# A change to a kernel

A Trainium2 kernel in raw Bass. Each change is traced through the code before it is run; then its result is given, and at the end why.

## The inputs

From the reference program:

~~~python
D_MODEL = 1024
BATCH = 1
SEQ = 256
DEPTH = 2
RMS_EPS = 1e-6
GLA_HEADS = 4
GLA_KEY_DIM = 64
GLA_VALUE_DIM = 128
GLA_GATE_RANK = 16
GLA_GATE_NORMALIZER = 16.0
GLA_CHUNK = 64
LRU_WIDTH = 512
LRU_BLOCKS = 8
LRU_CONV_WIDTH = 4
LRU_C = 8.0
DIL_PATTERNS = ((128, 1), (512, 4), (2048, 16))
N_PATTERNS = 3
DIL_HEADS = 4
DIL_HEAD_DIM = 128
ATTN_BLOCK = 128
ROPE_THETA = 500000.0
ROPE_DIMS = DIL_HEAD_DIM // 4
N_BRANCHES = 3
BRANCH_WIDTH = 512
N_EXPERTS = 16
N_GROUPS = 4
EXPERTS_PER_GROUP = N_EXPERTS // N_GROUPS
TOPK_GROUPS = 1
TOP_K = 2
EXPERT_FF = 512
MOE_BLOCK = 256
IN_SPLITS = (GLA_HEADS * GLA_KEY_DIM, GLA_HEADS * GLA_KEY_DIM, GLA_HEADS * GLA_VALUE_DIM,
             GLA_HEADS * GLA_VALUE_DIM, GLA_GATE_RANK, LRU_WIDTH, LRU_WIDTH,
             3 * N_PATTERNS * DIL_HEADS * DIL_HEAD_DIM, N_BRANCHES * D_MODEL)
IN_COLS = sum(IN_SPLITS)
kernel_name = 'hybrid_gla_rglru_dilated_moe'
~~~

The reference program's inputs, by name, type and shape:

~~~text
x: float32 [1, 256, 1024]
positions: int32 [1, 256]
norm1_gain: float32 [2, 1024]
w_in: float32 [2, 1024, 10256]
gla_gate_up: float32 [2, 16, 256]
gla_gate_bias: float32 [2, 256]
gla_out_gain: float32 [2, 128]
lru_conv_w: float32 [2, 4, 512]
lru_conv_b: float32 [2, 512]
lru_w_a: float32 [2, 8, 64, 64]
lru_b_a: float32 [2, 512]
lru_w_x: float32 [2, 8, 64, 64]
lru_b_x: float32 [2, 512]
lru_lambda: float32 [2, 512]
q_norm_gain: float32 [2, 128]
k_norm_gain: float32 [2, 128]
w_branch: float32 [2, 3, 512, 1024]
w_out: float32 [2, 1024, 1024]
norm2_gain: float32 [2, 1024]
router_w: float32 [1024, 16]
router_b: float32 [16]
w_gate: float32 [2, 16, 1024, 512]
w_up: float32 [2, 16, 1024, 512]
w_down: float32 [2, 16, 512, 1024]
~~~

## The kernel

This version passes the check below. Parts that the changes do not touch are left out, as marked.

~~~python
from contextlib import ExitStack
import numpy as np
import concourse.bass as bass
from concourse import mybir
F32 = mybir.dt.float32
F32R = mybir.dt.float32r
I32 = mybir.dt.int32
ALU = mybir.AluOpType
ACT = mybir.ActivationFunctionType
AX = mybir.AxisListType
P = 128
D = 1024
T = 256
NT = T // P
DC = D // P
DEPTH = 2
EPS = 1e-6
HG, DK, DV, CH = 4, 64, 128, 64
RANK = 16
W = 512
WC = W // P
TAPS = 4
NPAT, NH, DH = 3, 4, 128
PATTERNS = ((128, 1), (512, 4), (2048, 16))
ROPE = 16
THETA = 500000.0
ASCALE = float(DH) ** -0.5
NE, NG, FF = 16, 4, 512
FC = FF // P
CAP = 64
PAIRS = NE // 2
NPASS = T // CAP
UNIT = 4096
BLK = 1024
RING = 6
MIX_RING = 4
BASE = 1
C_QK, C_VA, C_OG, C_LOW = 0, 512, 1024, 1536
C_XB = C_LOW + RANK
C_YB = C_XB + W
C_Q = C_YB + W
C_K = C_Q + NPAT * 512
C_V = C_K + NPAT * 512
C_G = C_V + NPAT * 512
TIME_MAJOR = {C_VA} | {a + 512 * p for a in (C_Q, C_K, C_V) for p in range(NPAT)}
MIXER_UNITS = ([("in", C_QK), ("in", C_VA), ("in", C_XB), ("in", C_YB), ("in", C_OG)]
# ... lines 47 to 53 left out
MIX_USES = [len(MIXER_UNITS[s:: MIX_RING]) if s < MIX_RING else 0 for s in range(RING)]
UNIT_JOBS = list(range(2, 16)) + [16, 19, 18, 20, 23, 22, 24, 25, 27, 29, 29]
SPLIT_UNITS = [k for k, (kind, _) in enumerate(MIXER_UNITS) if kind == "in"]
SPLIT_JOBS = [UNIT_JOBS[k] for k in SPLIT_UNITS]
SPLITS = len(SPLIT_UNITS)
QUARTERS = 4
QUARTER = UNIT // QUARTERS
GATE, UP, DOWN = (0, 1), (2, 3), (4, 5)
J_NORM1, J_QK, J_VA, J_XB, J_YB, J_OG, J_Q, J_K, J_V, J_G = 0, 2, 3, 4, 5, 6, 7, 10, 13, 16
GATE_JOBS = (("g", 0, 0), ("p", 0, 0), ("g", 0, 1), ("p", 0, 1),
             ("g", 1, 0), ("p", 1, 0), ("g", 1, 1), ("p", 1, 1),
             ("g", 2, 0), ("g", 2, 1), ("p", 2, 0), ("p", 2, 1))
J_OUT = J_G + len(GATE_JOBS)
J_NORM2 = J_OUT + NT
JOBS = J_NORM2 + NT
STEPS = NH * NT
def columns(widths):
    out, at = {}, 0
    for name, width in widths:
        out[name] = (at, at + width)
        at += width
    return out, at
CONST, NCONST = columns([
# ... lines 77 to 79 left out
PAR, NPAR = columns([
# ... lines 81 to 83 left out
def build(nc, x, positions, const, par, gain2, w_in, w_branch, w_out, w_gate, w_up, w_down, out):
    with ExitStack() as ctx:
        def sb(name, shape, dt=F32):
            return ctx.enter_context(nc.sbuf_tensor(name, shape, dt))
        class Signal:
            def __init__(self, name, per, base=0):
                self.sem = ctx.enter_context(nc.semaphore(name))
                self.per = per
                self.base = base
            def at(self, l, k):
                return l * self.per + k + self.base
        def sem(name):
            return ctx.enter_context(nc.semaphore(name))
        ring = sb("ring", [P, MIX_RING, UNIT])
        with nc.sbuf_tensor("w_hi", [P, QUARTERS, QUARTER], F32R) as w_hi, \
                nc.sbuf_tensor("w_lo", [P, QUARTERS, QUARTER], F32R) as w_lo:
            pass
        ring_down = sb("ring_down", [P, RING - MIX_RING, UNIT])
        arena = sb("arena", [P, 16 * BLK])
        hn = sb("hn", [P, NT * D])
        hT_hi = sb("hT_hi", [P, DC, T], F32R)
        hT_lo = sb("hT_lo", [P, DC, T], F32R)
        xs = sb("xs", [P, NT, D])
        cst = sb("cst", [P, NCONST])
        prm = sb("prm", [P, NPAR])
        g2 = sb("g2", [P, DC])
# ... lines 110 to 112 left out
        pairs_end = sb("pairs_end", [1, 1], I32)
        pos_i = sb("pos_i", [P, NT], I32)
        slotp = [ctx.enter_context(nc.psum_tensor(f"slot{i}", [P, 1024], F32)) for i in range(2)]
        M0 = ctx.enter_context(nc.psum_tensor("M0", [P, 1024], F32))
        M1 = ctx.enter_context(nc.psum_tensor("M1", [P, 1024], F32))
        def c(name):
            a, b = CONST[name]
            return cst[:, a:b]
        def q(name):
            a, b = PAR[name]
            return prm[:, a:b]
        def blk(i, n=1, off=0, width=None):
            a = i * BLK + off
            return arena[:, a:a + (width or n * BLK)]
        def h0(a, b):
            return hn[:, a:b]
        ident, ones = c("ident"), c("ones")
        eps, one = c("eps"), c("one")
        def slot_mem(slot):
            return ring[:, slot, :] if slot < MIX_RING else ring_down[:, slot - MIX_RING, :]
        hT = blk(0, 2).rearrange("p (c t) -> p c t", c=DC)
        diag = blk(2, width=NT * P)
        rope_tmp = blk(8, width=4 * P).rearrange("p (i r) -> p i r", i=4)
# ... lines 136 to 144 left out
        gsc, gsq = blk(14), blk(15)
# ... lines 146 to 165 left out
        def rt(i, n=NT * NE):
            return blk(5, off=32 * i, width=n)
        ss, sd, rinv = small[:, 0:2], small[:, 2:4], small[:, 4:6]
# ... lines 169 to 178 left out
        loaded = [sem(f"loaded{s}") for s in range(RING)]
        consts_in, x_in, x_out = sem("consts_in"), sem("x_in"), sem("x_out")
        par_in, gain2_in = sem("par_in"), sem("gain2_in")
        setup_step, setup_act, rope_ready = sem("setup_step"), sem("setup_act"), sem("rope_ready")
        pairs_known = sem("pairs_known")
        job_done = Signal("job_done", JOBS)
# ... lines 185 to 189 left out
        rms_sq, rms_sd, diag_ready = (Signal(n, 2 * NT) for n in ("rms_sq", "rms_sd", "diag_ready"))
# ... lines 191 to 210 left out
        sel_ready, sel_hot, xg_ps, xg_sb = sem("sel_ready"), sem("sel_hot"), sem("xg_ps"), sem("xg_sb")
        gate_ps, gu_ps, silu_ready, h_ready = sem("gate_ps"), sem("gu_ps"), sem("silu_ready"), sem("h_ready")
        hT_ps, hT_sb, selT_ps, selT_sb = sem("hT_ps"), sem("hT_sb"), sem("selT_ps"), sem("selT_sb")
        y_ps, y_sb, mix_ps = sem("y_ps"), sem("y_sb"), sem("mix_ps")
        x_add = [sem(f"x_add{t}") for t in range(NT)]
        slot_done = (gate_ps, gate_ps, gu_ps, gu_ps, y_ps, y_ps)
        block = ctx.enter_context(nc.Block())
        settled = sem("settled")
        def settle(eng):
            eng.sem_inc(settled, 1)
        def uses(slot, l, start, k):
            return l * MIX_USES[slot] + start + k
        def quarter_of(weights, m, qt):
            if MIXER_UNITS[SPLIT_UNITS[m]][1] in TIME_MAJOR:
                return weights[:, qt * QUARTER:(qt + 1) * QUARTER]
            return weights.rearrange("p (c n) -> p c n", c=DC)[:, :, qt * P:(qt + 1) * P]
        def quarter_part(part, m, qt):
            a = part[:, qt, :]
            return a if MIXER_UNITS[SPLIT_UNITS[m]][1] in TIME_MAJOR else a.rearrange("p (c n) -> p c n", c=DC)
        @block.sync
        def _(sp):
            sp.dma_start(pos_i[:, :], positions.rearrange("b (t p) -> p (b t)", p=P),
                         allow_slow_non_contiguous=True).then_inc(consts_in, 16)
            sp.dma_start(cst[:, :], const).then_inc(consts_in, 16)
            sp.dma_start(xs[:, :, :], x.rearrange("b (t p) d -> p (b t) d", p=P)).then_inc(x_in, 16)
            sp.dma_start(prm[:, :], par[0]).then_inc(par_in, 16)
            sp.dma_start(g2[:, :], gain2[0]).then_inc(gain2_in, 16)
            with sp.Fori(0, DEPTH) as l:
                sp.wait_ge(pairs_known, l + 1)
                settle(sp)
                start = sp.value_load(pairs_end[0:1, 0:1], min_val=0, max_val=DEPTH * NPASS * PAIRS)
                def unit_used(k):
                    if k in SPLIT_UNITS:
                        sp.wait_ge(lo_ready.sem, lo_ready.at(l, QUARTERS * (SPLIT_UNITS.index(k) + 1)))
                    else:
                        sp.wait_ge(job_done.sem, job_done.at(l, UNIT_JOBS[k] + 1))
                def mixer_unit(k):
                    slot = k % MIX_RING
                    kind, at = MIXER_UNITS[k]
                    if k < MIX_RING:
                        sp.wait_ge(slot_done[slot], start + BASE)
                    else:
                        unit_used(k - MIX_RING)
                    settle(sp)
                    dst = ring[:, slot, :]
                    if kind == "in":
                        src = w_in[bass.ds(l, 1), :, at:at + 512].rearrange("o (c p) n -> p (o c) n", p=P)
                        dst = dst.rearrange("p (c n) -> p c n", c=DC)
                    elif kind == "branch":
                        src = w_branch[bass.ds(l, 1), at].rearrange("o (c p) n -> p (o c) n", p=P)
                        dst = dst.rearrange("p (c n) -> p c n", c=WC)
                    else:
                        src = w_out[bass.ds(l, 1), at * 512:(at + 1) * 512].rearrange("o (c p) n -> p (o c) n", p=P)
                        dst = dst.rearrange("p (c n) -> p c n", c=WC)
                    sp.dma_start(dst, src).then_inc(loaded[slot], 16)
                for k in range(len(MIXER_UNITS)):
                    mixer_unit(k)
                def expert_weights(slot, it):
                    w = (w_gate, w_up, w_down)[slot // 2]
                    e = 2 * (it % PAIRS) + slot % 2
                    rows = FC if slot in DOWN else DC
                    src = w[bass.ds(l, 1), bass.ds(e, 1)].rearrange("o e (c p) n -> p (o e c) n", p=P)
                    sp.dma_start(slot_mem(slot).rearrange("p (c n) -> p c n", c=rows), src)\
                        .then_inc(loaded[slot], 16)
                last_unit = [max(k for k in range(len(MIXER_UNITS)) if k % MIX_RING == slot) for slot in range(MIX_RING)]
                for slot in DOWN:
                    sp.wait_ge(job_done.sem, job_done.at(l, SPLIT_JOBS[-1] + 1))
                    settle(sp)
                    expert_weights(slot, start)
                for slot in sorted(range(MIX_RING), key=lambda slot: UNIT_JOBS[last_unit[slot]]):
                    unit_used(last_unit[slot])
                    settle(sp)
                    expert_weights(slot, start)
                def pair(it):
                    for slot in range(RING):
                        sp.wait_ge(slot_done[slot], it + BASE)
                        settle(sp)
                        expert_weights(slot, it)
                with sp.Fori(start + 1, start + PAIRS) as it:
                    pair(it)
                sp.wait_ge(job_done.sem, job_done.at(l, JOBS))
                settle(sp)
                nxt = (l + 1) % DEPTH
                sp.wait_ge(pairs_known, l + 2)
                sp.dma_start(prm[:, :], par[bass.ds(nxt, 1)].rearrange("o p n -> p (o n)")).then_inc(par_in, 16)
                settle(sp)
                end = sp.value_load(pairs_end[0:1, 0:1], min_val=0, max_val=DEPTH * NPASS * PAIRS)
                with sp.If(end > start + PAIRS):
                    with sp.Fori(start + PAIRS, end) as it:
                        pair(it)
                sp.wait_ge(x_add[NT - 1], end + BASE)
                sp.dma_start(g2[:, :], gain2[bass.ds(nxt, 1)].rearrange("o p n -> p (o n)")).then_inc(gain2_in, 16)
            sp.dma_start(out.rearrange("b (t p) d -> p (b t) d", p=P), xs[:, :, :]).then_inc(x_out, 16)
            sp.wait_ge(x_out, 16)
            sp.wait_ge(par_in, 16 * (DEPTH + 1))
            sp.wait_ge(gain2_in, 16 * (DEPTH + 1))
        @block.tensor
        def _(pe):
            mm = nc.tensor.matmul
# ... lines 310 to 312 left out
            with pe.Fori(0, DEPTH) as l:
# ... lines 314 to 316 left out
                for t in range(NT):
                    pe.wait_ge(x_add[t], start + BASE)
                pe.wait_ge(par_in, 16 * l + 16)
                def weights(k, rows):
                    slot = k % MIX_RING
                    pe.wait_ge(loaded[slot], 16 * uses(slot, l, start, k // MIX_RING + 1))
                    return ring[:, slot, :].rearrange("p (c n) -> p c n", c=rows)
                def taken_wait(j):
                    pe.wait_ge(taken[j % 2].sem, taken[j % 2].at(l, j // 2 + 1))
                def open_slot(j):
                    pe.wait_ge(taken[j % 2].sem, taken[j % 2].at(l, j // 2))
                    return slotp[j % 2]
                def transposes(j, n):
                    o = open_slot(j)
                    t = j - (J_NORM1, J_NORM2)[n]
                    pe.wait_ge(diag_ready.sem, diag_ready.at(l, NT * n + t + 1))
                    for cc in range(DC):
                        last = mm(o[:, cc * P:(cc + 1) * P], xs[:, t, cc * P:(cc + 1) * P],
                                  diag[:, t * P:(t + 1) * P], start=True, stop=True)
                    last.then_inc(job_done.sem, 1)
                PARTS = ((w_hi, hT_hi), (w_hi, hT_lo), (w_lo, hT_hi))
                def quarter_done(qt, last):
                    last.then_inc(quarter_used.sem if qt < QUARTERS - 1 else job_done.sem, 1)
                def channel_major(j, middle=None):
                    m = SPLIT_JOBS.index(j)
                    o = open_slot(j)
                    for qt in range(QUARTERS):
                        pe.wait_ge(lo_ready.sem, lo_ready.at(l, QUARTERS * m + qt + 1))
                        for cc in range(DC):
                            for i, (w, h) in enumerate(PARTS):
                                last = mm(o[:, qt * T:(qt + 1) * T], quarter_part(w, m, qt)[:, cc, :], h[:, cc, :],
                                          start=cc == i == 0, stop=cc == DC - 1 and i == 2)
                        quarter_done(qt, last)
                        if qt == 1 and middle:
                            middle()
                def time_major(j):
                    m = SPLIT_JOBS.index(j)
                    o = open_slot(j)
                    for qt in range(QUARTERS):
                        pe.wait_ge(lo_ready.sem, lo_ready.at(l, QUARTERS * m + qt + 1))
                        for t in range(NT):
                            for cc in range(2 * qt, 2 * qt + 2):
                                for i, (w, h) in enumerate(PARTS):
                                    last = mm(o[:, t * 512:(t + 1) * 512], h[:, cc, t * P:(t + 1) * P],
                                              w[:, qt, (cc % 2) * 512:(cc % 2 + 1) * 512],
                                              start=cc == i == 0, stop=cc == DC - 1 and i == 2)
                        quarter_done(qt, last)
                def branch_major(j, k, rhs, col0, middle=None):
                    wv = weights(k, WC)
                    o = open_slot(j)
                    for m in range(4):
                        for cc in range(WC):
                            last = mm(o[:, m * T:(m + 1) * T], wv[:, cc, col0 + m * P:col0 + (m + 1) * P],
                                      rhs[:, cc, :], start=cc == 0, stop=cc == WC - 1)
                        if m == 1 and middle:
                            middle()
                    last.then_inc(job_done.sem, 1)
# ... lines 374 to 393 left out
                def lru_gates(name, dst):
                    wv = q(name).rearrange("p (c n) -> p c n", c=WC)
                    for cc in range(WC):
                        last = mm(dst[:, cc * T:(cc + 1) * T], wv[:, cc, :], xcv[:, cc, :], start=True, stop=True)
                    last.then_inc(lru_ps.sem, 1)
# ... lines 399 to 486 left out
                def att_prob_transposes(s):
                    t = s % NT
                    pe.wait_ge(prob_ready.sem, prob_ready.at(l, s + 1))
                    if s >= 1:
                        pe.wait_ge(probT_sb.sem, probT_sb.at(l, s))
                    for i in range(NPAT * (t + 1)):
                        last = nc.tensor.transpose(M1[:, i * P:(i + 1) * P], prob[:, i * P:(i + 1) * P], ident)
                    last.then_inc(probT_ps.sem, 1)
                def att_out(s):
                    h, t = s // NT, s % NT
                    pe.wait_ge(probT_sb.sem, probT_sb.at(l, s + 1))
                    pe.wait_ge(sc_sb.sem, sc_sb.at(l, min(s + 2, STEPS)))
                    n = NPAT * (t + 1)
                    for i in range(n):
                        p, kt = i // (t + 1), i % (t + 1)
                        last = mm(M0[:, 896:1024], v_att[p][:, kt * 512 + h * P:kt * 512 + (h + 1) * P],
                                  probT[:, i * P:(i + 1) * P], start=i == 0, stop=i == n - 1, skip_group_check=True)
                    last.then_inc(ao_ps.sem, 1)
# ... lines 505 to 524 left out
                for t in range(NT):
                    o = open_slot(J_OUT + t)
                    for first in (0, WC):
                        if t == 0:
                            pe.wait_ge(merged_ready.sem, merged_ready.at(l, 3 if first == 0 else 4))
                        for half in range(2):
                            for cc in range(first, first + WC):
                                last = mm(o[:, half * 512:(half + 1) * 512], mg[:, cc, t * P:(t + 1) * P],
                                          wo[cc // WC][:, cc % WC, half * 512:(half + 1) * 512],
                                          start=cc == 0, stop=cc == DC - 1)
                    last.then_inc(job_done.sem, 1)
                for t in range(NT):
                    transposes(J_NORM2 + t, 1)
# ... lines 538 to 550 left out
                mm(M1[:, 512:512 + NE], ones, member[:, NE:2 * NE], start=False, stop=True,
                   skip_group_check=True).then_inc(rank_ps.sem, 1)
                G0, G1 = slotp
                def gather(n):
                    pe.wait_ge(sel_hot, n + 1)
                    pe.wait_ge(xg_sb, n + BASE)
                    for cc in range(DC):
                        for t in range(NT):
                            last = mm(G0[:, cc * P:(cc + 1) * P], hn[:, t * D + cc * P:t * D + (cc + 1) * P],
                                      sel[:, t * P:(t + 1) * P], start=t == 0, stop=t == NT - 1)
                    last.then_inc(xg_ps, 1)
                def expert_loaded(slot, it):
                    pe.wait_ge(loaded[slot], 16 * uses(slot, l, it, MIX_USES[slot] + 1))
                gather(start + l)
                pe.wait_ge(pairs_known, l + 2)
                settle(pe)
                end = pe.value_load(pairs_end[0:1, 0:1], min_val=0, max_val=DEPTH * NPASS * PAIRS)
                with pe.Fori(start, end) as it:
                    pe.wait_ge(sel_ready, it + l + 1)
                    for t in range(NT):
                        last = nc.tensor.transpose(G1[:, t * P:(t + 1) * P], selw[:, t * P:(t + 1) * P], ident)
                    last.then_inc(selT_ps, 1)
                    pe.wait_ge(xg_sb, it + l + 1 + BASE)
                    pe.wait_ge(x_add[0], it + BASE)
                    for stage, slots in enumerate((GATE, UP)):
                        for cc in range(DC):
                            for i in range(2):
                                if cc == 0:
                                    expert_loaded(slots[i], it)
                                wv = slot_mem(slots[i]).rearrange("p (c n) -> p c n", c=DC)
                                last = mm(M0[i * CAP:(i + 1) * CAP, stage * FF:(stage + 1) * FF],
                                          xgT[:, cc, i * CAP:(i + 1) * CAP], wv[:, cc, :],
                                          start=cc == 0, stop=cc == DC - 1)
                        last.then_inc((gate_ps, gu_ps)[stage], 1)
                    gather(it + l + 1)
                    pe.wait_ge(h_ready, it + 1)
                    pe.wait_ge(x_add[1], it + BASE)
                    for f in range(FC):
                        last = nc.tensor.transpose(M1[:, FF + f * P:FF + (f + 1) * P], hs[:, f * P:(f + 1) * P], ident)
                    last.then_inc(hT_ps, 1)
                    pe.wait_ge(hT_sb, it + 1)
                    pe.wait_ge(selT_sb, it + 1)
                    for half in range(2):
                        for f in range(FC):
                            for i in range(2):
# ... lines 596 to 598 left out
                                last = mm(G1[i * CAP:(i + 1) * CAP, half * 512:(half + 1) * 512],
                                          hTs[:, f * P + i * CAP:f * P + (i + 1) * CAP],
                                          wv[:, f, half * 512:(half + 1) * 512], start=f == 0, stop=f == FC - 1)
                    last.then_inc(y_ps, 1)
                    pe.wait_ge(y_sb, 2 * it + 2)
                    for t in range(NT):
                        o = (M0, M1)[t]
                        for half in range(2):
                            last = mm(o[:, half * 512:(half + 1) * 512], selT[:, t * P:(t + 1) * P],
                                      ysb[:, half * 512:(half + 1) * 512], start=True, stop=True)
                        last.then_inc(mix_ps, 1)
        @block.scalar
        def _(act):
            A = nc.scalar.activation
            act.wait_ge(setup_act, 1)
# ... lines 614 to 616 left out
            with act.Fori(0, DEPTH) as l:
# ... lines 618 to 620 left out
                def high_part(m, qt):
                    k = SPLIT_UNITS[m]
                    slot = k % MIX_RING
                    if qt == 0:
                        act.wait_ge(loaded[slot], 16 * uses(slot, l, start, k // MIX_RING + 1))
                    if m:
                        if qt < QUARTERS - 1:
                            act.wait_ge(quarter_used.sem, quarter_used.at(l, (QUARTERS - 1) * (m - 1) + qt + 1))
                        else:
                            act.wait_ge(job_done.sem, job_done.at(l, SPLIT_JOBS[m - 1] + 1))
                    A(quarter_part(w_hi, m, qt), quarter_of(ring[:, slot, :], m, qt), ACT.Copy)\
                        .then_inc(hi_ready.sem, 1)
                def done(j):
                    if j in SPLIT_JOBS[:-1]:
                        for qt in range(QUARTERS - 1):
                            high_part(SPLIT_JOBS.index(j) + 1, qt)
                    act.wait_ge(job_done.sem, job_done.at(l, j + 1))
                    return slotp[j % 2]
                def last_quarter(j):
                    if j in SPLIT_JOBS[:-1]:
                        high_part(SPLIT_JOBS.index(j) + 1, QUARTERS - 1)
                def norm_stats(n, t):
                    A((gsq, gsc)[t], xs[:, t, :], ACT.Square, accum_out=ss[:, t:t + 1]).then_inc(rms_sq.sem, 1)
                    act.wait_ge(rms_sq.sem, rms_sq.at(l, NT * n + t + 1))
                    A(sd[:, t:t + 1], ss[:, t:t + 1], ACT.Sqrt, bias=eps, scale=1.0 / D).then_inc(rms_sd.sem, 1)
                for t in range(NT):
                    act.wait_ge(x_add[t], start + BASE)
                    norm_stats(0, t)
                act.wait_ge(par_in, 16 * l + 16)
# ... lines 650 to 706 left out
                def take_qk(u):
                    j = J_Q + u
                    o = done(j)
                    if u == 3:
                        act.wait_ge(brB_ready.sem, brB_ready.at(l, 1))
                    A(qk_raw[u], o[:, :], ACT.Copy).then_inc(taken[j % 2].sem, 1)
                    last_quarter(j)
                    if u == 0:
                        act.wait_ge(gqk_ready.sem, gqk_ready.at(l, 1))
                    if u >= 2:
                        act.wait_ge(att_in.sem, att_in.at(l, u - 1))
                    act.wait_ge(taken[j % 2].sem, taken[j % 2].at(l, j // 2 + 1))
                    for g in range(NT * NH):
                        s = slice(g * DH, (g + 1) * DH)
                        w = A(sq_att[:, s], qk_raw[u][:, s], ACT.Square, accum_out=asum[:, g:g + 1])
                    w.then_inc(att_sq.sem, 1)
                    act.wait_ge(att_sq.sem, att_sq.at(l, u + 1))
                    A(asd[u % 2], asum, ACT.Sqrt, bias=eps, scale=1.0 / DH).then_inc(att_sd.sem, 1)
                take_qk(0)
                act.wait_ge(kdT_ps.sem, kdT_ps.at(l, 1))
                A(kdT, M0[:, 0:512], ACT.Copy).then_inc(kdT_sb.sem, 1)
                take_qk(1)
                take_qk(2)
                act.wait_ge(go_ps.sem, go_ps.at(l, 1))
                A(gsq, M1[:, :], ACT.Square).then_inc(go_sq.sem, 1)
                take_qk(3)
                act.wait_ge(gmean_ps.sem, gmean_ps.at(l, 1))
                A(gsq, M0[:, :], ACT.Sqrt, bias=eps).then_inc(grms.sem, 1)
                for u in range(6):
                    j = J_K + 1 + u
                    if u < 2:
                        take_qk(4 + u)
                    elif j < J_G:
                        o = done(j)
                        if u == 4:
                            act.wait_ge(att_in.sem, att_in.at(l, 6))
# ... lines 743 to 802 left out
        def _(dve):
            v = nc.vector
            setup = [0]
            def first(ins):
                setup[0] += 1
                ins.then_inc(setup_step, 1)
                dve.wait_ge(setup_step, setup[0])
# ... lines 810 to 832 left out
            with dve.Fori(0, DEPTH) as l:
# ... lines 834 to 837 left out
                def link(ins):
                    step[0] += 1
                    ins.then_inc(dve_step.sem, 1)
                    dve.wait_ge(dve_step.sem, dve_step.at(l, step[0]))
                def done(j):
                    dve.wait_ge(job_done.sem, job_done.at(l, j + 1))
                    return slotp[j % 2]
                def take_done(j):
                    dve.wait_ge(taken[j % 2].sem, taken[j % 2].at(l, j // 2 + 1))
                def diagonal(n, t):
                    dve.wait_ge(rms_sd.sem, rms_sd.at(l, NT * n + t + 1))
                    link(v.reciprocal(rinv[:, t:t + 1], sd[:, t:t + 1]))
                    v.tensor_scalar(diag[:, t * P:(t + 1) * P], ident, rinv[:, t:t + 1], None,
                                    ALU.mult).then_inc(diag_ready.sem, 1)
                low_parts = [0]
                def split_to(m, qt):
                    for i in range(low_parts[0], QUARTERS * m + qt + 1):
                        n, part = i // QUARTERS, i % QUARTERS
                        dve.wait_ge(hi_ready.sem, hi_ready.at(l, i + 1))
                        v.tensor_tensor(quarter_part(w_lo, n, part),
                                        quarter_of(ring[:, SPLIT_UNITS[n] % MIX_RING, :], n, part),
                                        quarter_part(w_hi, n, part), ALU.subtract).then_inc(lo_ready.sem, 1)
                    low_parts[0] = max(low_parts[0], QUARTERS * m + qt + 1)
                def take_hT(n, t, gain):
                    j = (J_NORM1, J_NORM2)[n] + t
                    o = done(j)
                    v.tensor_tensor(hT[:, :, t * P:(t + 1) * P], o[:, :].rearrange("p (c t) -> p c t", c=DC),
                                    gain.unsqueeze(2).broadcast_to((P, DC, P)), ALU.mult)\
                        .then_inc(taken[j % 2].sem, 1)
# ... lines 867 to 951 left out
                def qk_norm(u):
                    split_to(6 + u, 3)
                    dve.wait_ge(att_sd.sem, att_sd.at(l, u + 1))
                    link(v.reciprocal(arinv, asd[u % 2]))
                    raw = qk_raw[u].rearrange("p (g d) -> p g d", d=DH)
                    for g in range(NT * NH):
                        w = v.scalar_tensor_tensor(out=raw[:, g], in0=raw[:, g], scalar=arinv[:, g:g + 1],
                                                   in1=q("q_gain" if u < NPAT else "k_gain"),
                                                   op0=ALU.mult, op1=ALU.mult)
                    link(w)
                    x1 = raw[:, :, 0:ROPE].rearrange("p (t h) d -> p t h d", t=NT)
                    x2 = raw[:, :, ROPE:2 * ROPE].rearrange("p (t h) d -> p t h d", t=NT)
                    cs = cosb[:, :, :].unsqueeze(2).broadcast_to((P, NT, NH, ROPE))
                    sn = sinb[:, :, :].unsqueeze(2).broadcast_to((P, NT, NH, ROPE))
                    tmp = [rope_tmp[:, i, :].rearrange("p (t h d) -> p t h d", t=NT, h=NH) for i in range(4)]
                    v.tensor_tensor(tmp[0], x1, cs, ALU.mult)
                    v.tensor_tensor(tmp[1], x2, sn, ALU.mult)
                    v.tensor_tensor(tmp[2], x2, cs, ALU.mult)
                    link(v.tensor_tensor(tmp[3], x1, sn, ALU.mult))
                    v.tensor_tensor(x1, tmp[0], tmp[1], ALU.subtract)
                    v.tensor_tensor(x2, tmp[2], tmp[3], ALU.add).then_inc(att_in.sem, 1)
# ... lines 973 to 988 left out
                                               in1=M0[:, 768 + g * P:768 + (g + 1) * P], op0=ALU.mult, op1=ALU.add)
                w.then_inc(state_ready.sem, 1)
                qk_norm(2)
                qk_norm(3)
                dve.wait_ge(grms.sem, grms.at(l, 1))
                take_done(J_OG)
                link(v.reciprocal(gsq, gsq))
# ... lines 996 to 999 left out
                                        gsq[:, hh * 512:(hh + 1) * 512].rearrange("p (g t) -> p g t", g=2),
                                        og.rearrange("p (g h t) -> p g h t", g=2, h=2)[:, :, hh, :], ALU.mult)
                w.then_inc(brA_ready.sem, 1)
                for u in (4, 5):
                    qk_norm(u)
                for i in range(len(GATE_JOBS)):
                    kind, n, half = GATE_JOBS[i]
# ... lines 1007 to 1047 left out
                def e16(i):
                    return rt(i).rearrange("p (t e) -> p t e", t=NT)
                def e4(i, n=NT * NG):
                    return rt(i, n).rearrange("p (t g) -> p t g", t=NT)
                def per_tile(ap):
                    return ap.unsqueeze(2).broadcast_to((P, NT, NE))
# ... lines 1054 to 1075 left out
                def first_max(dst, src, keys, top, shape):
                    key = blk(5, off=672, width=shape[1] * shape[2]).rearrange("p (t e) -> p t e", t=NT)
                    kt = blk(5, off=712, width=NT)
                    link(v.tensor_reduce(top, src, AX.X, ALU.max))
                    link(v.tensor_tensor(key, src, top.unsqueeze(2).broadcast_to(shape), ALU.is_equal))
                    link(v.tensor_tensor(key, key, keys.unsqueeze(1).broadcast_to(shape), ALU.mult))
                    link(v.tensor_reduce(kt, key, AX.X, ALU.max))
                    link(v.tensor_tensor(dst, key, kt.unsqueeze(2).broadcast_to(shape), ALU.is_equal))
# ... lines 1084 to 1107 left out
                def select(n, it):
# ... lines 1109 to 1111 left out
                    for i in range(2):
                        sv = sel.rearrange("p (t i s) -> p i t s", t=NT, i=2)[:, i]
                        w = v.tensor_tensor(sv, c("iota")[:, bass.ds(base, CAP)].unsqueeze(1).broadcast_to((P, NT, CAP)),
                                            rank2[:, bass.ds(e + i, 1), :].rearrange("p o t -> p (o t)").unsqueeze(2)
                                            .broadcast_to((P, NT, CAP)), ALU.is_equal)
                    w.then_inc(sel_hot, 1)
                    dve.wait_ge(sel_hot, n + 1)
                    for i in range(2):
                        w = v.tensor_tensor(selw.rearrange("p (t i s) -> p i t s", t=NT, i=2)[:, i],
# ... lines 1121 to 1123 left out
                    w.then_inc(sel_ready, 1)
                def take_gather(n):
                    dve.wait_ge(xg_ps, n + 1 + BASE)
                    v.tensor_tensor(xgT, slotp[0][:, :].rearrange("p (c s) -> p c s", c=DC),
                                    g2[:, :].unsqueeze(2).broadcast_to((P, DC, P)), ALU.mult).then_inc(xg_sb, 1)
                select(start + l, start)
                link(v.tensor_reduce(mxc, M1[0:1, 512:512 + NE], AX.X, ALU.max))
                link(v.tensor_scalar(cmp4, c("caps")[0:1, :], mxc, None, ALU.is_lt))
                link(v.tensor_reduce(npass, cmp4, AX.X, ALU.add))
                link(v.scalar_tensor_tensor(out=total_pairs, in0=npass, scalar=float(PAIRS), in1=total_pairs,
                                            op0=ALU.mult, op1=ALU.add))
                v.tensor_copy(pairs_end[0:1, 0:1], total_pairs).then_inc(pairs_known, 1)
                dve.wait_ge(pairs_known, l + 2)
                settle(dve)
                end = dve.value_load(pairs_end[0:1, 0:1], min_val=0, max_val=DEPTH * NPASS * PAIRS)
                take_gather(start + l)
                with dve.Fori(start, end) as it:
                    dve.wait_ge(selT_ps, it + 1 + BASE)
                    dve.wait_ge(xg_ps, it + l + 1 + BASE)
                    select(it + l + 1, it + 1)
                    dve.wait_ge(silu_ready, it + 1)
                    dve.wait_ge(gu_ps, it + 1 + BASE)
                    v.tensor_tensor(hs, silu_g, M0[:, FF:2 * FF], ALU.mult).then_inc(h_ready, 1)
                    take_gather(it + l + 1)
                    dve.wait_ge(y_ps, it + 1 + BASE)
                    v.tensor_copy(ysb[:, 512:1024], slotp[1][:, 512:1024]).then_inc(y_sb, 1)
                    for t in range(NT):
                        dve.wait_ge(mix_ps, NT * it + t + 1 + BASE)
                        v.tensor_tensor(xs[:, t, :], xs[:, t, :], (M0, M1)[t][:, :], ALU.add).then_inc(x_add[t], 1)
                assert step[0] == dve_step.per, step[0]
def constants(router_w, router_b):
    k = np.zeros((P, NCONST), np.float32)
    def put(name, value):
        a, b = CONST[name]
        k[:, a:b] = value
# ... lines 1159 to 1181 left out
        def put(name, value, rows=P):
            s, e = PAR[name]
            k[l, 0:rows, s:e] = value
        def cols(v):
            return v.reshape(-1, P).T
        def blocks(w):
            o = np.zeros((P, WC, P), np.float32)
            for n in range(2 * WC):
                b = (n % 2) * 64
                o[b:b + 64, n // 2, b:b + 64] = w[n]
            return o.reshape(P, -1)
# ... lines 1193 to 1207 left out
def kernel(**inputs):
# ... lines 1209 to 1219 left out
    args = [nc.dram_tensor(f"in_{n}", v.shape, mybir.dt.from_np(v.dtype), kind="ExternalInput").ap()
            for n, v in arrays.items()]
    out = nc.dram_tensor("out_x", a["x"].shape, F32, kind="ExternalOutput").ap()
# ... lines 1223 to 1226 left out
~~~

## The check

Each version is built for the chip and then run in the instruction-level simulator with its race detector on. The run must end, and the outputs must be finite and agree with the reference within bounds. A version can fail by a data race, a semaphore race, a deadlock, NaN or inf, wrong values, a read of memory that it has not written, or a refusal by the build. The simulator fills memory that was never written with NaN and refuses most reads of bytes that still belong to an earlier tile.

## Change 1, to the kernel above

~~~diff
--- before.py
+++ after.py
@@ -32,7 +32,7 @@
 NPASS = T // CAP
 UNIT = 4096
 BLK = 1024
-RING = 6
+RING = 8
 MIX_RING = 4
 BASE = 1
 C_QK, C_VA, C_OG, C_LOW = 0, 512, 1024, 1536
@@ -58,7 +58,7 @@
 SPLITS = len(SPLIT_UNITS)
 QUARTERS = 4
 QUARTER = UNIT // QUARTERS
-GATE, UP, DOWN = (0, 1), (2, 3), (4, 5)
+GATE, UP, DOWN, GATE_ODD = (0, 1), (2, 3), (4, 5), (6, 7)
 J_NORM1, J_QK, J_VA, J_XB, J_YB, J_OG, J_Q, J_K, J_V, J_G = 0, 2, 3, 4, 5, 6, 7, 10, 13, 16
 GATE_JOBS = (("g", 0, 0), ("p", 0, 0), ("g", 0, 1), ("p", 0, 1),
              ("g", 1, 0), ("p", 1, 0), ("g", 1, 1), ("p", 1, 1),
@@ -98,7 +98,7 @@
         with nc.sbuf_tensor("w_hi", [P, QUARTERS, QUARTER], F32R) as w_hi, \
                 nc.sbuf_tensor("w_lo", [P, QUARTERS, QUARTER], F32R) as w_lo:
             pass
-        ring_down = sb("ring_down", [P, RING - MIX_RING, UNIT])
+        ring_down = sb("ring_down", [P, len(DOWN), UNIT])
         arena = sb("arena", [P, 16 * BLK])
         hn = sb("hn", [P, NT * D])
         hT_hi = sb("hT_hi", [P, DC, T], F32R)
@@ -129,7 +129,9 @@
         ident, ones = c("ident"), c("ones")
         eps, one = c("eps"), c("one")
         def slot_mem(slot):
-            return ring[:, slot, :] if slot < MIX_RING else ring_down[:, slot - MIX_RING, :]
+            if slot in GATE_ODD:
+                return blk(8 + 4 * GATE_ODD.index(slot), 4)
+            return ring_down[:, DOWN.index(slot), :] if slot in DOWN else ring[:, slot, :]
         hT = blk(0, 2).rearrange("p (c t) -> p c t", c=DC)
         diag = blk(2, width=NT * P)
         rope_tmp = blk(8, width=4 * P).rearrange("p (i r) -> p i r", i=4)
@@ -213,13 +215,19 @@
         hT_ps, hT_sb, selT_ps, selT_sb = sem("hT_ps"), sem("hT_sb"), sem("selT_ps"), sem("selT_sb")
         y_ps, y_sb, mix_ps = sem("y_ps"), sem("y_sb"), sem("mix_ps")
         x_add = [sem(f"x_add{t}") for t in range(NT)]
-        slot_done = (gate_ps, gate_ps, gu_ps, gu_ps, y_ps, y_ps)
+        slot_done = (gate_ps, gate_ps, gu_ps, gu_ps, y_ps, y_ps, gate_ps, gate_ps)
         block = ctx.enter_context(nc.Block())
         settled = sem("settled")
         def settle(eng):
             eng.sem_inc(settled, 1)
-        def uses(slot, l, start, k):
-            return l * MIX_USES[slot] + start + k
+        def arrivals(slot, l, start, k):
+            return 16 * (l * MIX_USES[slot] + k) + start * (8 if slot in GATE else 16)
+        def expert_arrivals(slot, l, it):
+            if slot in GATE:
+                return 16 * (l + 1) * MIX_USES[slot] + 8 * it + 16
+            if slot in GATE_ODD:
+                return 8 * it + 8
+            return 16 * (l + 1) * MIX_USES[slot] + 16 * (it + 1)
         def quarter_of(weights, m, qt):
             if MIXER_UNITS[SPLIT_UNITS[m]][1] in TIME_MAJOR:
                 return weights[:, qt * QUARTER:(qt + 1) * QUARTER]
@@ -234,7 +242,6 @@
             sp.dma_start(cst[:, :], const).then_inc(consts_in, 16)
             sp.dma_start(xs[:, :, :], x.rearrange("b (t p) d -> p (b t) d", p=P)).then_inc(x_in, 16)
             sp.dma_start(prm[:, :], par[0]).then_inc(par_in, 16)
-            sp.dma_start(g2[:, :], gain2[0]).then_inc(gain2_in, 16)
             with sp.Fori(0, DEPTH) as l:
                 sp.wait_ge(pairs_known, l + 1)
                 settle(sp)
@@ -265,8 +272,13 @@
                     sp.dma_start(dst, src).then_inc(loaded[slot], 16)
                 for k in range(len(MIXER_UNITS)):
                     mixer_unit(k)
+                    if k == MIX_RING - 1:
+                        sp.wait_ge(x_add[NT - 1], start + BASE)
+                        settle(sp)
+                        sp.dma_start(g2[:, :], gain2[bass.ds(l, 1)].rearrange("o p n -> p (o n)"))\
+                            .then_inc(gain2_in, 16)
                 def expert_weights(slot, it):
-                    w = (w_gate, w_up, w_down)[slot // 2]
+                    w = (w_gate, w_up, w_down, w_gate)[slot // 2]
                     e = 2 * (it % PAIRS) + slot % 2
                     rows = FC if slot in DOWN else DC
                     src = w[bass.ds(l, 1), bass.ds(e, 1)].rearrange("o e (c p) n -> p (o e c) n", p=P)
@@ -281,13 +293,26 @@
                     unit_used(last_unit[slot])
                     settle(sp)
                     expert_weights(slot, start)
-                def pair(it):
-                    for slot in range(RING):
+                sp.wait_ge(job_done.sem, job_done.at(l, J_OUT + NT))
+                settle(sp)
+                for slot in GATE_ODD:
+                    expert_weights(slot, start + 1)
+                def refill(slots, it):
+                    for slot in slots:
                         sp.wait_ge(slot_done[slot], it + BASE)
                         settle(sp)
                         expert_weights(slot, it)
-                with sp.Fori(start + 1, start + PAIRS) as it:
-                    pair(it)
+                def refill_gate(slots, it):
+                    for slot in slots:
+                        sp.wait_ge(gate_ps, it - 1 + BASE)
+                        settle(sp)
+                        expert_weights(slot, it)
+                with sp.Fori(start + 2, start + PAIRS, 2) as it:
+                    refill(UP + DOWN, it - 1)
+                    refill_gate(GATE, it)
+                    refill(UP + DOWN, it)
+                    refill_gate(GATE_ODD, it + 1)
+                refill(UP + DOWN, start + PAIRS - 1)
                 sp.wait_ge(job_done.sem, job_done.at(l, JOBS))
                 settle(sp)
                 nxt = (l + 1) % DEPTH
@@ -296,14 +321,15 @@
                 settle(sp)
                 end = sp.value_load(pairs_end[0:1, 0:1], min_val=0, max_val=DEPTH * NPASS * PAIRS)
                 with sp.If(end > start + PAIRS):
-                    with sp.Fori(start + PAIRS, end) as it:
-                        pair(it)
-                sp.wait_ge(x_add[NT - 1], end + BASE)
-                sp.dma_start(g2[:, :], gain2[bass.ds(nxt, 1)].rearrange("o p n -> p (o n)")).then_inc(gain2_in, 16)
+                    with sp.Fori(start + PAIRS, end, 2) as it:
+                        refill_gate(GATE, it)
+                        refill(UP + DOWN, it)
+                        refill_gate(GATE_ODD, it + 1)
+                        refill(UP + DOWN, it + 1)
             sp.dma_start(out.rearrange("b (t p) d -> p (b t) d", p=P), xs[:, :, :]).then_inc(x_out, 16)
             sp.wait_ge(x_out, 16)
             sp.wait_ge(par_in, 16 * (DEPTH + 1))
-            sp.wait_ge(gain2_in, 16 * (DEPTH + 1))
+            sp.wait_ge(gain2_in, 16 * DEPTH)
         @block.tensor
         def _(pe):
             mm = nc.tensor.matmul
@@ -319,7 +345,7 @@
                 pe.wait_ge(par_in, 16 * l + 16)
                 def weights(k, rows):
                     slot = k % MIX_RING
-                    pe.wait_ge(loaded[slot], 16 * uses(slot, l, start, k // MIX_RING + 1))
+                    pe.wait_ge(loaded[slot], arrivals(slot, l, start, k // MIX_RING + 1))
                     return ring[:, slot, :].rearrange("p (c n) -> p c n", c=rows)
                 def taken_wait(j):
                     pe.wait_ge(taken[j % 2].sem, taken[j % 2].at(l, j // 2 + 1))
@@ -551,28 +577,30 @@
                 mm(M1[:, 512:512 + NE], ones, member[:, NE:2 * NE], start=False, stop=True,
                    skip_group_check=True).then_inc(rank_ps.sem, 1)
                 G0, G1 = slotp
-                def gather(n):
-                    pe.wait_ge(sel_hot, n + 1)
-                    pe.wait_ge(xg_sb, n + BASE)
-                    for cc in range(DC):
+                def gather(n, chunks=range(DC)):
+                    if chunks[0] == 0:
+                        pe.wait_ge(sel_hot, n + 1)
+                        pe.wait_ge(xg_sb, n + BASE)
+                    for cc in chunks:
                         for t in range(NT):
                             last = mm(G0[:, cc * P:(cc + 1) * P], hn[:, t * D + cc * P:t * D + (cc + 1) * P],
                                       sel[:, t * P:(t + 1) * P], start=t == 0, stop=t == NT - 1)
-                    last.then_inc(xg_ps, 1)
+                    if chunks[-1] == DC - 1:
+                        last.then_inc(xg_ps, 1)
                 def expert_loaded(slot, it):
-                    pe.wait_ge(loaded[slot], 16 * uses(slot, l, it, MIX_USES[slot] + 1))
+                    pe.wait_ge(loaded[slot], expert_arrivals(slot, l, it))
                 gather(start + l)
                 pe.wait_ge(pairs_known, l + 2)
                 settle(pe)
                 end = pe.value_load(pairs_end[0:1, 0:1], min_val=0, max_val=DEPTH * NPASS * PAIRS)
-                with pe.Fori(start, end) as it:
+                def pair(it, odd):
                     pe.wait_ge(sel_ready, it + l + 1)
                     for t in range(NT):
                         last = nc.tensor.transpose(G1[:, t * P:(t + 1) * P], selw[:, t * P:(t + 1) * P], ident)
                     last.then_inc(selT_ps, 1)
                     pe.wait_ge(xg_sb, it + l + 1 + BASE)
                     pe.wait_ge(x_add[0], it + BASE)
-                    for stage, slots in enumerate((GATE, UP)):
+                    for stage, slots in enumerate((GATE_ODD if odd else GATE, UP)):
                         for cc in range(DC):
                             for i in range(2):
                                 if cc == 0:
@@ -582,12 +610,13 @@
                                           xgT[:, cc, i * CAP:(i + 1) * CAP], wv[:, cc, :],
                                           start=cc == 0, stop=cc == DC - 1)
                         last.then_inc((gate_ps, gu_ps)[stage], 1)
-                    gather(it + l + 1)
+                    gather(it + l + 1, range(0, 4))
                     pe.wait_ge(h_ready, it + 1)
                     pe.wait_ge(x_add[1], it + BASE)
                     for f in range(FC):
                         last = nc.tensor.transpose(M1[:, FF + f * P:FF + (f + 1) * P], hs[:, f * P:(f + 1) * P], ident)
                     last.then_inc(hT_ps, 1)
+                    gather(it + l + 1, range(4, 6))
                     pe.wait_ge(hT_sb, it + 1)
                     pe.wait_ge(selT_sb, it + 1)
                     for half in range(2):
@@ -600,6 +629,7 @@
                                           hTs[:, f * P + i * CAP:f * P + (i + 1) * CAP],
                                           wv[:, f, half * 512:(half + 1) * 512], start=f == 0, stop=f == FC - 1)
                     last.then_inc(y_ps, 1)
+                    gather(it + l + 1, range(6, DC))
                     pe.wait_ge(y_sb, 2 * it + 2)
                     for t in range(NT):
                         o = (M0, M1)[t]
@@ -607,6 +637,9 @@
                             last = mm(o[:, half * 512:(half + 1) * 512], selT[:, t * P:(t + 1) * P],
                                       ysb[:, half * 512:(half + 1) * 512], start=True, stop=True)
                         last.then_inc(mix_ps, 1)
+                with pe.Fori(start, end, 2) as it:
+                    pair(it, False)
+                    pair(it + 1, True)
         @block.scalar
         def _(act):
             A = nc.scalar.activation
@@ -622,7 +655,7 @@
                     k = SPLIT_UNITS[m]
                     slot = k % MIX_RING
                     if qt == 0:
-                        act.wait_ge(loaded[slot], 16 * uses(slot, l, start, k // MIX_RING + 1))
+                        act.wait_ge(loaded[slot], arrivals(slot, l, start, k // MIX_RING + 1))
                     if m:
                         if qt < QUARTERS - 1:
                             act.wait_ge(quarter_used.sem, quarter_used.at(l, (QUARTERS - 1) * (m - 1) + qt + 1))
@@ -640,7 +673,7 @@
                     if j in SPLIT_JOBS[:-1]:
                         high_part(SPLIT_JOBS.index(j) + 1, QUARTERS - 1)
                 def norm_stats(n, t):
-                    A((gsq, gsc)[t], xs[:, t, :], ACT.Square, accum_out=ss[:, t:t + 1]).then_inc(rms_sq.sem, 1)
+                    A(blk(3 + t), xs[:, t, :], ACT.Square, accum_out=ss[:, t:t + 1]).then_inc(rms_sq.sem, 1)
                     act.wait_ge(rms_sq.sem, rms_sq.at(l, NT * n + t + 1))
                     A(sd[:, t:t + 1], ss[:, t:t + 1], ACT.Sqrt, bias=eps, scale=1.0 / D).then_inc(rms_sd.sem, 1)
                 for t in range(NT):
@@ -711,6 +744,8 @@
                         act.wait_ge(brB_ready.sem, brB_ready.at(l, 1))
                     A(qk_raw[u], o[:, :], ACT.Copy).then_inc(taken[j % 2].sem, 1)
                     last_quarter(j)
+                def qk_stats(u):
+                    j = J_Q + u
                     if u == 0:
                         act.wait_ge(gqk_ready.sem, gqk_ready.at(l, 1))
                     if u >= 2:
@@ -723,19 +758,24 @@
                     act.wait_ge(att_sq.sem, att_sq.at(l, u + 1))
                     A(asd[u % 2], asum, ACT.Sqrt, bias=eps, scale=1.0 / DH).then_inc(att_sd.sem, 1)
                 take_qk(0)
+                qk_stats(0)
                 act.wait_ge(kdT_ps.sem, kdT_ps.at(l, 1))
                 A(kdT, M0[:, 0:512], ACT.Copy).then_inc(kdT_sb.sem, 1)
                 take_qk(1)
+                qk_stats(1)
                 take_qk(2)
+                qk_stats(2)
                 act.wait_ge(go_ps.sem, go_ps.at(l, 1))
                 A(gsq, M1[:, :], ACT.Square).then_inc(go_sq.sem, 1)
                 take_qk(3)
                 act.wait_ge(gmean_ps.sem, gmean_ps.at(l, 1))
                 A(gsq, M0[:, :], ACT.Sqrt, bias=eps).then_inc(grms.sem, 1)
+                qk_stats(3)
                 for u in range(6):
                     j = J_K + 1 + u
                     if u < 2:
                         take_qk(4 + u)
+                        qk_stats(4 + u)
                     elif j < J_G:
                         o = done(j)
                         if u == 4:
@@ -989,7 +1029,7 @@
                                                in1=M0[:, 768 + g * P:768 + (g + 1) * P], op0=ALU.mult, op1=ALU.add)
                 w.then_inc(state_ready.sem, 1)
                 qk_norm(2)
-                qk_norm(3)
+                split_to(9, 3)
                 dve.wait_ge(grms.sem, grms.at(l, 1))
                 take_done(J_OG)
                 link(v.reciprocal(gsq, gsq))
@@ -1000,7 +1040,7 @@
                                         gsq[:, hh * 512:(hh + 1) * 512].rearrange("p (g t) -> p g t", g=2),
                                         og.rearrange("p (g h t) -> p g h t", g=2, h=2)[:, :, hh, :], ALU.mult)
                 w.then_inc(brA_ready.sem, 1)
-                for u in (4, 5):
+                for u in (3, 4, 5):
                     qk_norm(u)
                 for i in range(len(GATE_JOBS)):
                     kind, n, half = GATE_JOBS[i]
@@ -1144,9 +1184,9 @@
                     dve.wait_ge(silu_ready, it + 1)
                     dve.wait_ge(gu_ps, it + 1 + BASE)
                     v.tensor_tensor(hs, silu_g, M0[:, FF:2 * FF], ALU.mult).then_inc(h_ready, 1)
-                    take_gather(it + l + 1)
                     dve.wait_ge(y_ps, it + 1 + BASE)
                     v.tensor_copy(ysb[:, 512:1024], slotp[1][:, 512:1024]).then_inc(y_sb, 1)
+                    take_gather(it + l + 1)
                     for t in range(NT):
                         dve.wait_ge(mix_ps, NT * it + t + 1 + BASE)
                         v.tensor_tensor(xs[:, t, :], xs[:, t, :], (M0, M1)[t][:, :], ALU.add).then_inc(x_add[t], 1)
~~~

### Trace

1. Hunks in order.
 - `RING = 8` and `GATE_ODD = (6, 7)`: two more `loaded` semaphores. `ring_down` is sized by `len(DOWN)`, so it stays at two units.
 - `slot_mem`: slots 6 and 7 live in the arena, `blk(8, 4)` and `blk(12, 4)`.
 - `slot_done` has eight entries. `arrivals` and `expert_arrivals` replace `uses`.
 - `g2`: the first load and the end-of-layer load become one load per layer after mixer unit 3. The wait on `x_add` at the end of the layer goes.
 - SP: `refill` and `refill_gate`, loops of step 2, early loads of slots 6 and 7. The final `gain2_in` wait becomes `16 * DEPTH`.
 - PE: `gather` in three parts (bank pair G0), pairs alternating GATE and GATE_ODD.
 - ACT: norm scratch goes to `blk(3 + t)`; `qk_stats` is split off, with u = 3 after `grms`.
 - DVE: `split_to(9, 3)` replaces `qk_norm(3)` there, and `qk_norm(3)` runs later; `take_gather` follows the `ysb` copy.

2. Space. `ring_down` was `RING - MIX_RING` = 2 units and is `len(DOWN)` = 2 units. The arena does not grow, so there is no new SBUF.

3. Do the `loaded` counts agree? For slot 0 with start = 0, l = 0, the mixer contributes 16·MIX_USES, and the load for pair 0 brings it to 16·MIX_USES + 16, which matches `8 * it + 16` at it = 0. The SP loop runs it = 2, 4, 6, so GATE has 4 loads, and at it = 6 the count is 16·MIX_USES + 64 = 8·6 + 16 plus the mixer share. A layer has a multiple of 8 pairs, so `start * 8` is right for the next layer. GATE_ODD loads pairs 1, 3, 5, 7: at it = 1 the wait is 16, at it = 7 it is 64. UP and DOWN load 0, then 1 and 2, 3 and 4, 5 and 6, then 7 by `refill(UP + DOWN, start + PAIRS - 1)`. All counts agree.

4. Can a refill overwrite weights in use? `refill_gate(GATE, it)` waits `gate_ps >= it - 1 + BASE`, which pair it − 2 meets by finishing its gate stage. For it = 2 that is a count of 2, one from BASE and one from pair 0. `refill_gate(GATE_ODD, it + 1)` waits `it + BASE`, met by pair it − 1, the previous odd one. UP and DOWN still wait for the previous pair. One load per slot is in flight at a time, so the warning in the Trainium skill's page "DMA: Bandwidth & Descriptors" about two DMAs sharing one semaphore does not bite.

5. Does the SP order deadlock? In trip it = 2, `refill(UP + DOWN, 1)` waits on `y_ps` of pair 0, which needs only loads already issued. GATE for pair 2 then waits on pair 0's gate. UP and DOWN for pair 2 wait for pair 1, whose odd weights were issued before the loop. The extra-pass loop starts with GATE, then UP and DOWN, and each predecessor is likewise issued. No cycle.

6. Does the split gather deadlock? PE chunks 0 to 3 wait for `sel_hot`, which DVE gives near the start of the trip, and `xg_sb` of the preceding gather. DVE then waits `silu_ready`, `gu_ps`, `y_ps`; PE reaches `y_ps` without needing `take_gather`. Chunks 6 and 7 follow and raise `xg_ps`, DVE takes the gather, and PE waits only on `y_sb`. `xgT` is rewritten after `xg_ps`, which is behind all gate and up matmuls of the pair; MATMULs complete in program order. Closed by `if chunks[-1] == DC - 1`.

7. The reordered q/k work. ACT issues `take_qk(3)`, whose `done` and `last_quarter` give the high parts of m = 9, before the wait on `gmean_ps`. DVE's `split_to(9, 3)` therefore has its `hi_ready`. DVE then waits `grms`, which ACT gives before `qk_stats(3)`. `qk_norm(3)` needs `att_sd` 4, which `qk_stats(3)` supplies after `att_in` 2 from `qk_norm(1)`. `qk_stats(5)` waits `att_in` 4, so `asd[1]` is free. No cycle. The `link` count per layer is unchanged.

8. Arena slots 6 and 7 against earlier users of blocks 8 to 15. The load waits `job_done.at(l, J_OUT + NT)`, after every output-projection matmul. `gsq` and `gsc` no longer receive the norm squares: `A(blk(3 + t), ...)`. The placement of the remaining views, including those of the expert phase, is in left-out lines, so overlap with blocks 3, 4 and 8 to 15 cannot be settled there.

9. The `g2` move. In layer l the load waits `x_add[NT - 1] >= start + BASE`. For l = 1, start is the previous layer's end, so every `x_add[1]` of that layer is counted, and the last `take_gather` is ahead of it on DVE. In layer 0 the setup's BASE satisfies it. Two loads give `16 * DEPTH`. The read of `g2` itself is covered.

10. The removed block also carried a wait: `sp.wait_ge(x_add[NT - 1], end + BASE)`. What else depended on it? After the layer loop SP issues `sp.dma_start(out.rearrange(...), xs[:, :, :])`. That DMA reads `xs`, which DVE writes by `v.tensor_tensor(xs[:, t, :], xs[:, t, :], ..., ALU.add).then_inc(x_add[t], 1)`. In the passing code the removed wait, in the last layer, stood before it.

11. Is there a substitute in the last layer, l = 1? Say end = start + 8. SP's last waits are those of `refill(UP + DOWN, start + 7)`, which ask `y_ps >= start + 7 + BASE`, that is pair start + 6's down products. Then come `job_done.at(l, JOBS)`, `pairs_known` 3, the `prm` DMA, `value_load`, and an `If` not taken. None concerns `x_add`. The new `x_add` wait in the mixer part is for `start + BASE`, before any pair of this layer. So pair start + 7's two additions, and pair start + 6's too, are unordered with the output DMA. With extra passes the last wait is `y_ps >= end - 1 + BASE`, and the same holes remain.

12. Could engine order or `settle` close it? `settle` only raises `settled`. The Trainium skill's architecture page says the engines run in parallel and synchronize only through semaphores, and SP and DVE are different engines. `sp.wait_ge(x_out, 16)` follows the DMA and orders nothing before it. The DMA reads `xs` while the last pair still has its gate, up, down and mix stages to run, on any schedule.

13. Weighing. The counts, refills, gather and q/k order close. The output DMA of `xs` has lost its only wait on the final `x_add`. The unordered read and write of `xs` is a data race, which the detector would report; without it the output would also lack the last pairs' contribution. The unseen arena views could add a race but are not needed. The forecast is a data race on `xs`.

Verdict before the run: it fails with a data race (chance of passing: 4 in 100).

### Result

The version failed with a data race.

~~~text
RaceCondition: Single-core race (core 0)
WRITE(xs) without proper synchronization with prior op READ(xs) that updates x_out to 16, but this WRITE only waited on x_out >= 0. The prior op is SDMA packets on HWDGE queue of SP (qSPDynamicHW) engines 0,1,2,3,4,5,6,7,8,9,10,11,12,13,14,15 (#154 on engine 0).
Prior Instruction I-624 :  SP DMACopy out=[dt.float32@out_x_set:[[1024, 128], [131072, 2], [1, 1024]]] in=[dt.float32@xs_set:[[2048, 128], [1024, 2], [1, 1024]]] queue=qSPDynamicHW mode=Copy oob_is_err=True cce_op=AluOpType.bypass single_packet=False ant_dge_precooked=True  update:S[x_out]+=16
Current Instruction I-5404 : DVE TensorTensor wait:S[mix_ps]>=R[DVE_tmp_5401] out=[dt.float32@xs_set:[[2048, 128], [1, 1024]]] in=[dt.float32@xs_set:[[2048, 128], [1, 1024]], dt.float32@M0_set:[[1024, 128], [1, 1024]]] op=AluOpType.add  update:S[x_add0]++1
~~~

## Trying a fix

Steps 10 and 11 found this: SP's I-624 reads `xs` while DVE's I-5404 has still to write it and waits only on `mix_ps`. The repair supplies the final `x_add[NT - 1]` wait once, after the layer loop, leaving the next layer's early weight loads free.

~~~diff
--- before.py
+++ after.py
@@ -327,4 +327,8 @@
                         refill_gate(GATE_ODD, it + 1)
                         refill(UP + DOWN, it + 1)
+            sp.wait_ge(pairs_known, DEPTH + 1)
+            settle(sp)
+            final = sp.value_load(pairs_end[0:1, 0:1], min_val=0, max_val=DEPTH * NPASS * PAIRS)
+            sp.wait_ge(x_add[NT - 1], final + BASE)
             sp.dma_start(out.rearrange("b (t p) d -> p (b t) d", p=P), xs[:, :, :]).then_inc(x_out, 16)
             sp.wait_ge(x_out, 16)
~~~

`pairs_known` reaches `DEPTH + 1` with the last count, so `final` is the last layer's end. `x_add[1]` reaches `final + BASE` only after the last addition, and DVE's `x_add[0]` additions precede it. DVE needs nothing that SP issues later, so no deadlock arises. The new risks are a value load outside the loop and a second fault hidden in left-out arena views. The reported read came in the last layer, after both mixers, which makes the latter small. Chance of passing: 88 in 100.

The patched version passed the check.

The run confirms that the restored wait closes the race and that the value load after the loop works; the patched version was not run on a chip. The patch cures the fault and keeps every part of the change. Its `pairs_known` wait repeats one that SP has already passed, so it adds no order. The forecast's "came in the last layer" is off: SP's read stands after the layer loop.

## Why change 1 failed

The rule that decides the case is from the Trainium skill's architecture page: engines run in parallel and synchronize only through semaphores. Before the change, `sp.wait_ge(x_add[NT - 1], end + BASE)` in the last layer stood between the expert loops and the output DMA and protected its read of `xs`. A chip could be harmed too, since the stored rows can lack the last sums (not run).

The trace in hindsight. Steps 10 and 11 decided it. Both hold, but for one detail of step 11: of the waits in `refill(UP + DOWN, start + 7)`, those for the UP slots ask `gu_ps`, and only those for the DOWN slots ask `y_ps`. Neither orders the last additions.

Step 12 is false in "still has its gate, up, down and mix stages to run, on any schedule". Nothing forces that. A late SP could issue the DMA after some of those stages, or after all additions; the access is merely unordered. Step 13's "would also lack" shares this: the output could lack them.

Step 9's "The read of `g2` itself is covered" and the setup's BASE rest on left-out lines, and step 8 left the arena views open. The patched version keeps both parts of the change and passes, so under the simulator these doubts close.

To carry over. When a change moves a DMA and deletes the wait in front of it, list every later access that relied on the same wait, on that queue or on another engine through a semaphore that the queue raises. A final output DMA after the loop is one such access.
